# A change to a kernel

A Trainium2 kernel in raw Bass. Each change is traced through the code before it is run; then its result is given, and at the end why.

## The inputs

From the reference program:

~~~python
D_MODEL = 1024
BATCH = 1
SEQ = 1024
DEPTH = 1
DEC_BATCH = 1
DEC_SEQ = 1024
PAST_LEN = 128
MIX_W = D_MODEL
POOL_W = MIX_W // 2
N_POOL = 4
POOL_GROUP = POOL_W // N_POOL
POOL_WINDOWS = (2, 4, 8, 16)
HEAD_DIM = 64
N_HEADS = (MIX_W - POOL_W) // HEAD_DIM
N_KV = 2
GROUP = N_HEADS // N_KV
Q_W = N_HEADS * HEAD_DIM
KV_W = N_KV * HEAD_DIM
IN_W = POOL_W + Q_W + 2 * KV_W
AX_DIM = HEAD_DIM // 2
ROPE_THETA = 10000.0
GRID_W = 64
Q_BLOCK = 128
D_FF = ((8 * D_MODEL // 3 + 255) // 256) * 256
PLE_DIM = 256
EPS = 1e-6
kernel_name = "hybrid_pool_gqa_axial_encoder"
_drawn_inputs = setup_inputs
def setup_inputs(seed: int = 0) -> dict:
    key = jax.random.key(seed)
    ks = jax.random.split(key, 24)
    f32 = jnp.float32
    def nrm(k, shape, scale):
        return jax.random.normal(k, shape, f32) * scale
    def gain(k, shape):
        return 1.0 + 0.05 * jax.random.normal(k, shape, f32)
    return {
        "x_prompt": nrm(ks[0], (BATCH, SEQ, D_MODEL), 1.0),
        "x_sample": nrm(ks[1], (DEC_BATCH, DEC_SEQ, D_MODEL), 1.0),
        "p_prompt": nrm(ks[2], (DEPTH, BATCH, SEQ, PLE_DIM), 1.0),
        "p_sample": nrm(ks[3], (DEPTH, DEC_BATCH, DEC_SEQ, PLE_DIM), 1.0),
        "ln_mix_pre": gain(ks[4], (DEPTH, D_MODEL)),
        "ln_mix_post": gain(ks[5], (DEPTH, D_MODEL)),
        "w_in": nrm(ks[6], (DEPTH, D_MODEL, IN_W), D_MODEL ** -0.5),
        "pool_w": nrm(ks[7], (DEPTH, N_POOL, POOL_GROUP, POOL_GROUP), POOL_GROUP ** -0.5),
        "pool_scale": gain(ks[8], (DEPTH, POOL_W)),
        "q_norm": gain(ks[9], (DEPTH, HEAD_DIM)),
        "k_norm": gain(ks[10], (DEPTH, HEAD_DIM)),
        "w_out": nrm(ks[11], (DEPTH, MIX_W, D_MODEL), MIX_W ** -0.5),
        "ln_ffn_pre": gain(ks[12], (DEPTH, D_MODEL)),
        "ln_ffn_post": gain(ks[13], (DEPTH, D_MODEL)),
        "w_gate": nrm(ks[14], (DEPTH, D_MODEL, D_FF), D_MODEL ** -0.5),
        "w_up": nrm(ks[15], (DEPTH, D_MODEL, D_FF), D_MODEL ** -0.5),
        "w_down": nrm(ks[16], (DEPTH, D_FF, D_MODEL), D_FF ** -0.5),
        "w_ple_proj": nrm(ks[17], (DEPTH, PLE_DIM, D_MODEL), PLE_DIM ** -0.5),
        "w_ple_gate": nrm(ks[18], (DEPTH, D_MODEL, D_MODEL), D_MODEL ** -0.5),
        "b_ple_gate": nrm(ks[19], (DEPTH, D_MODEL), 0.02),
    }
def setup_inputs(seed=0):
    import zlib
    import numpy as np
    out = dict(_drawn_inputs(seed))
    spreads = {}
    factors = {'q_norm': 8.0, 'k_norm': 8.0, 'b_ple_gate': 29.053}
    for name, (base, spread) in spreads.items():
        noise = np.random.default_rng([zlib.crc32(name.encode()), seed]).standard_normal(out[name].shape)
        drawn = base * np.exp(spread * noise) if base else spread * noise
        out[name] = __import__('jax').numpy.asarray(drawn.astype(out[name].dtype))
    for name, factor in factors.items():
        out[name] = (out[name] * factor).astype(out[name].dtype)
    return out
~~~

## The kernel

This version passes the check below. Parts that the changes do not touch are left out, as marked.

~~~python
import itertools
from collections import namedtuple
from contextlib import ExitStack, contextmanager
import numpy as np
import concourse.bass as bass
from concourse import mybir
F32 = mybir.dt.float32
F32R = mybir.dt.float32r
BF16 = mybir.dt.bfloat16
ALU = mybir.AluOpType
ACT = mybir.ActivationFunctionType
AX = mybir.AxisListType
P = 128
D = 1024
SEQ = 1024
NSEQ = 2
KT = D // P
NT = SEQ // P
# ... lines 19 to 34 left out
CH = 512
NCH = NSEQ * SEQ // CH
# ... lines 37 to 42 left out
NJ = DFF // P // 2
# ... lines 44 to 52 left out
        for part in range(len(DPART)):
# ... lines 54 to 56 left out
UNITS = ffn_units()
NU = len(UNITS)
NST = NU * NP
LASTP = len(DPART) - 1
FIRST_OF = {u.fill: u.n for u in reversed(UNITS)}
NG = NJ
# ... lines 63 to 67 left out
EV_OUT = tuple(evict_counts(k) for k in range(3))
# ... lines 69 to 74 left out
def fill_pieces(f):
    nk = UNITS[FIRST_OF[f]].nk
    return [(k, min(2, nk - k)) for k in range(0, nk, 2)]
FILL_USE = {}
PIECES = 0
for _f in (0, 5):
    FILL_USE[_f] = PIECES
    PIECES += NP * len(fill_pieces(_f))
POST_SQ = PIECES
PIECES += KT
# ... lines 85 to 96 stand in the diff
    return 16 * len(range(slot, uses, 3))
class Signal:
    def __init__(self, sem, start=0):
        self.sem, self.base, self.count = sem, start, 0
    def by(self, ins, n=1):
        ins.then_inc(self.sem, n)
# ... lines 103 to 136 left out
def encoder_layer(nc, x, p, ident_d, cos_d, sin_d, edge_d, g_mix_pre, g_mix_post, w_in, pool_w,
                  pool_scale, q_norm, k_norm, w_out, g_ffn_pre, g_ffn_post, w_gate, w_up, w_down,
                  w_proj, w_pgate, b_pgate, y):
    x1t_d = nc.dram_tensor("x1_turned", (NCH, P, KT, CH), F32, kind="Internal").ap()
    h2f_d = nc.dram_tensor("h2_forms", (NSEQ, P, NP, KG, CH), F32, kind="Internal").ap()
    fff_d = nc.dram_tensor("ff_forms", (NSEQ, P, NP, NJ, 2, CH), F32, kind="Internal").ap()
    f_d = nc.dram_tensor("f_turned", (NSEQ, P, KT, SEQ), F32, kind="Internal").ap()
    x2_d = nc.dram_tensor("x2_turned", (NSEQ, P, KT, SEQ), F32, kind="Internal").ap()
    x2s_d = nc.dram_tensor("x2_split", (P, KT, 2, 2, CH), F32, kind="Internal").ap()
    e_d = nc.dram_tensor("e_turned", (NSEQ, P, KT, SEQ), F32, kind="Internal").ap()
    top = ExitStack()
    with top:
        def sem(name):
            return top.enter_context(nc.semaphore(name))
        def sb(stack, name, shape, dt=F32):
            return stack.enter_context(nc.sbuf_tensor(name, shape, dt))
        ps = top.enter_context(nc.psum_tensor("ps", [P, 8, 512], F32))
# ... lines 154 to 156 left out
        gpost2 = sb(top, "gpost2", [P, KT])
# ... lines 158 to 252 left out
        cs3 = sb(s_y, "cs3", [P, SEQ])
        sb(s_y, "gate_raw", [P, 4 * CH])
# ... lines 255 to 261 left out
        sb(s_ring, "ring_front", [P, 2 * 4 * CH])
        xr = sb(s_ring, "xr", [P, 2, SEQ])
        s_ring.close()
        ring = sb(two, "ring", [P, 3, 2, 2, CH], F32R)
        s_praw = ExitStack()
        ptok = sb(s_praw, "ptok", [P, NSEQ, NT, PLE])
        pwraw = sb(s_praw, "pwraw", [P, 2, D])
        s_praw.close()
        ev = sb(two, "ev", [P, 3, 2, CH])
# ... lines 271 to 276 stand in the diff
        s_eo = ExitStack()
        eo = sb(s_eo, "eo", [P, 2, SEQ])
        s_eo.close()
        sumsq = sb(two, "sumsq", [P, SEQ])
        s_sum = ExitStack()
        sumhl = sb(s_sum, "sumhl", [P, 2, CH], F32R)
        s_sum.close()
        rnorm = sb(two, "rnorm", [P, SEQ])
        two.close()
        def acc_tile(b):
            return racc[:, b, KG - 1] if b < NP else rest[:]
        def x2_row(s, k):
            if s == 0:
                return reg[:, k, 0:2] if k < NP else reg[:, 1, 2:4]
            return reg[:, (0, 2, 3, 4, 5, 6)[k], 2:4] if k < 6 else ring[:, k - 6]
        GSLOT = (2 * NU) % 3
# ... lines 293 to 299 stand in the diff
            "x_turned", "ht_hi", "ht_split", "kv_done", "u_done", "q_done", "v_hi", "k_raw",
            "v_split", "u_out", "q_out", "u_turned", "u_stored", "k_stack", "k_turned", "k_stored",
# ... lines 302 to 304 left out
            "xd_in0", "xd_in1", "gains_in", "a_turned", "c_hi", "c_split", "mix_c0", "mix_done",
            "m_sum", "m_root", "mix_read", "x1_ready", "x1_sum", "x1_root", "h2_ready", "x1_turned", "x1_out",
# ... lines 307 to 315 left out
            "g_hi", "g_split", "gate_done", "proj_done", "sig_done", "prod_done", "y_ready",
            "y_turned", "y_out", "y_st0", "y_st1", "x2_hi", "x2_split", "x2_free", "fb_in", "xb_in0", "xb_in1",
            "sq_done0", "fx_done",
            "pads_set")}
        later = {**{f"op_in{i}": ("strip_in" + str(i + 2), 48 if i < 3 else 32) for i in range(6)},
                 "op_in6": ("xd_in0", 16 * NT), "fhi_out0": ("xd_in1", 16 * NT),
                 "fhi_out1": ("x1_stored", 16 * NSEQ * NT), "x2_row": ("raw_in0", 176), "e_out0": ("raw_in1", 176),
# ... lines 323 to 329 stand in the diff
        def at_least(name, n):
            return on(name), later[name][1] + n
# ... lines 332 to 364 left out
        def _(sp):
# ... lines 366 to 463 left out
            def stage_in(use, src):
                if use >= 3:
                    sp.wait_ge(S["stg_free"], use - 2)
                dst = stg[:, use % 3, 0:src.shape[1] * src.shape[2]]
                sp.dma_start(dst.rearrange("p (k n) -> p k n", n=src.shape[2]), src)\
                    .then_inc(S[f"stg_in{use % 3}"], 16)
            def fill_in(f, i):
                s, part = divmod(f, 5)
                if part:
                    k0, nk = DPART0[part - 1], DPART[part - 1]
                    sp.wait_ge(S["step_done"], NP * (FIRST_OF[f] - 1) + i + 1)
                    sp.dma_start(reg[:, i, 0:nk].rearrange("p k e n -> p k (e n)").bitcast(F32),
                                 fff_d[s, :, FORM[i], k0:k0 + nk].rearrange("p k e n -> p k (e n)"))\
                        .then_inc(on(f"op_in{i}"), 16)
# ... lines 478 to 480 left out
            def forms_landed(f):
                s, part = divmod(f, 5)
                pairs = DPART0[part - 1] + DPART[part - 1]
                for k in (1, 2):
                    sp.wait_ge(S[f"ev_out{k}"], 16 * EV_OUT[k][FIRST_OF[5 * s] + pairs])
                sp.wait_ge(S["g11_out"], 16 * (NG * s + pairs))
                for k in range(3):
                    sp.wait_ge(*at_least(f"fhi_out{k}", hi_landed(k, HI_USES * (NG * s + pairs))))
            def ff_rows(u, at, forms, e):
                return fff_d[u.seq, :, at:at + forms, u.j, e, :]
            def hi_out(u, r):
                n = NG * u.seq + u.j
                slot = (HI_USES * n + r) % 3
                if r < 4:
                    sp.wait_ge(S["f_hi"], 4 * n + r + 1)
                else:
                    sp.wait_ge(S["f_lo"], 4 * n + 4)
                at, forms, e = ((0, 1, 0), (3, 2, 0), (1, 2, 0), (5, 2, 0), (5, 2, 1))[r]
                src = fhi[:, slot] if forms == 2 else fhi[:, slot, 0:1]
                sp.dma_start(ff_rows(u, at, forms, e), src.bitcast(F32)).then_inc(on(f"fhi_out{slot}"), 16)
            def lo_out(u, r):
                n = NG * u.seq + u.j
                sp.wait_ge(S["f_lo"], 4 * n + r + 1)
                if r == 0:
                    sp.dma_start(ff_rows(u, 0, 1, 1), g11[:].unsqueeze(1)).then_inc(S["g11_out"], 16)
                else:
                    sp.dma_start(ff_rows(u, (0, 3, 1)[r], 2, 1), ev[:, r]).then_inc(S[f"ev_out{r}"], 16)
            def f_out(u, tile, done, row, half):
# ... lines 509 to 543 stand in the diff
                    sp.wait_ge(S["w_split"], NP * (NU - 1))
                else:
                    sp.wait_ge(S["g_split"], m - 1)
                sp.dma_start(gate_raw(m).rearrange("p (k n) -> p k n", n=P),
                             w_pgate[:, n * P:(n + 1) * P].rearrange("(k p) n -> p k n", p=P))\
                    .then_inc(S[f"ple_in{m % 2}"], 16)
            def x2_in(k):
                if k == KT - 1:
                    sp.wait_ge(S["a_end"], NU - 1)
                    sp.wait_ge(S["step_done"], NP * (NU - 2))
                    sp.wait_ge(*at_least("x2s_out", 32 * KT))
                else:
                    sp.wait_ge(S["step_done"], NP * (NU - 1) + k + 1)
                dst = x2_row(0, k).rearrange("p t e n -> p (t e n)").bitcast(F32)
                sem = on("x2_row") if k == KT - 1 else on(f"op_in{k}")
                sp.dma_start(dst, x2s_d[:, k].rearrange("p t e n -> p (t e n)")).then_inc(sem, 16)
            def e_store(m):
                s, n = divmod(m, KT)
                sp.wait_ge(*at_least("e_done", m + 1))
                sp.dma_start(e_d[s, :, n, :], eo[:, m % 2]).then_inc(on(f"e_out{m % 2}"), 16)
            sp.wait_ge(S["x1_stored"], NSEQ * NT * 16)
            for b in range(2):
                sp.wait_ge(S[f"h2_st{b}"], 32 * NP * NSEQ)
                sp.wait_ge(S[f"xa_in{b}"], (NSEQ * (NT // 2) + 1) * 16)
# ... lines 568 to 580 left out
            for u in UNITS:
                for i in range(NP):
# ... lines 583 to 591 left out
                    if u.n and i == 1:
# ... lines 593 to 596 left out
                        elif before.part == LASTP:
                            f_out(before, 2, "d_end", KG, 0)
                    if u.down and u.part == LASTP and i == 5:
                        f_out(u, 1, "d_sum", KG, 1)
                    if u.down and u.part == LASTP and i == 6:
                        f_out(u, 2, "a_end", 0, 0)
                    if i == 1 and u.n + 1 < NU:
# ... lines 604 to 611 stand in the diff
                    if u.n == NU - 1:
                        x2_in(i - 1 if i else KT - 1)
                    for f, n in FIRST_OF.items():
# ... lines 615 to 624 left out
            def e_in(m):
                s, n = divmod(m, KT)
                if m < 2:
                    sp.wait_ge(S["step_done"], NST)
                    sp.wait_ge(*at_least(f"e_out{m}", 16 * NSEQ * KT // 2))
                else:
                    sp.wait_ge(S["prod_done"], m - 1)
                sp.dma_start(er[:, m % 2], e_d[s, :, n, :]).then_inc(on(f"er_in{m % 2}"), 16)
            def residual_in(m):
                s, n = divmod(m, KT)
# ... lines 635 to 666 stand in the diff
                sp.dma_start(y[s * NT:(s + 1) * NT, :, n * P:(n + 1) * P].rearrange("t p n -> p t n"),
                             yrow[:, m % 2]).then_inc(S[f"y_st{m % 2}"], 16)
# ... lines 669 to 693 stand in the diff
            for b in range(2):
                sp.wait_ge(S[f"y_st{b}"], 16 * KT)
            alone(sp)
        @block.gpsimd
        def _(pool):
            step = Signal(S["step_g"])
            def go(ins):
                step.by(ins)
                pool.wait_ge(step.sem, step.value)
                alone(pool)
# ... lines 704 to 788 left out
            def sums(u, which):
                n = u.n
                s0, s1 = sum_block(u, 0), sum_block(u, 1)
                if which == 0:
# ... lines 793 to 795 left out
                    ins = nc.gpsimd.tensor_tensor(s0, raw_block(u, 0, 0), raw_block(u, 1, 0), ALU.subtract)
                elif which == 1:
# ... lines 798 to 801 left out
                    ins = nc.gpsimd.tensor_tensor(s1, raw_block(u, 1, 1), s0, ALU.subtract)
                elif which == 2:
                    ins = nc.gpsimd.tensor_tensor(raw_block(u, 1, 0), raw_block(u, 1, 0), raw_block(u, 1, 1),
                                                  ALU.add)
                else:
                    pool.wait_ge(S["w_split"], NP * n + 2)
                    ins = nc.gpsimd.tensor_tensor(s1, raw_block(u, 0, 1), s1, ALU.subtract)
                ins.then_inc(S["w_sums"], 1)
            def forms_of(u, which):
                n = NG * u.seq + u.j
                if which == 0:
                    pool.wait_ge(S["ff_done"], 4 * n + 3)
                    ins = nc.gpsimd.tensor_tensor(ev[:, 1, 1], ev[:, 1, 0], ev[:, 2, 0], ALU.subtract)
                elif which == 1:
                    pool.wait_ge(S["t_done"], 4 * n + 1)
                    ins = nc.gpsimd.tensor_tensor(ev[:, 2, 0], ev[:, 2, 0], g11[:], ALU.subtract)
                elif which == 2:
                    pool.wait_ge(S["t_done"], 4 * n + 2)
                    ins = nc.gpsimd.tensor_tensor(ev[:, 2, 1], ev[:, 1, 0], ev[:, 2, 0], ALU.subtract)
                else:
                    pool.wait_ge(S["ff_done"], 4 * n + 4)
                    pool.wait_ge(S["t_done"], 4 * n + 3)
                    ins = nc.gpsimd.tensor_tensor(ev[:, 0, 1], ev[:, 0, 0], ev[:, 2, 1], ALU.subtract)
                ins.then_inc(S["t_done"], 1)
            def add_base(u, which):
                pool.wait_ge(S["b_sum"], u.n + 1)
                t = acc_tile(acc_at(u, (0, 2, 3)[which]))
                nc.gpsimd.tensor_tensor(t, t, ev[:, 0], ALU.add).then_inc(S["acc_sum"], 1)
# ... lines 830 to 833 left out
            for u in UNITS:
                nxt = UNITS[u.n + 1] if u.n + 1 < NU else None
                for i in range(NP):
# ... lines 837 to 847 left out
                    n = row_at(u, i, 2)
                    if n is not None:
                        pool.wait_ge(S["x2_scaled"], n + 1)
# ... lines 851 to 859 stand in the diff
        def _(pe):
            def mm(out, lhs, rhs, start, stop):
                return nc.tensor.matmul(out, lhs, rhs, start=start, stop=stop)
# ... lines 863 to 1087 left out
            def embed_tile(m):
# ... lines 1089 to 1091 left out
                if m == 0:
                    pe.wait_ge(*at_least("ps_split", 1))
                if n >= 2:
                    pe.wait_ge(*at_least("e_done", m - 1))
# ... lines 1096 to 1106 left out
            pe.wait_ge(*at_least("e_done", 2 * KT))
# ... lines 1108 to 1122 left out
                for t in range(NT):
                    last = turn(ps[:, 6 + t // 4, (t % 4) * P:(t % 4 + 1) * P], sig[:, m % 2, t * P:(t + 1) * P])
                last.then_inc(S["y_turned"], 1)
# ... lines 1126 to 1132 stand in the diff
            for n, done in enumerate(("a_end", "b_sum", "c_end", "d_end")):
                pe.wait_ge(S[done], NU)
            pe.wait_ge(S["g_split"], 2)
            for j, k in enumerate(ROWS0):
                if k == KT - 1:
                    pe.wait_ge(*at_least("x2_row", 16))
                else:
                    pe.wait_ge(*at_least(f"op_in{k}", 16 * (2 * len(DPART) + 1)))
# ... lines 1141 to 1143 left out
            for m in range(2, 2 * KT):
                pe.wait_ge(S["g_split"], m + 1)
                pe.wait_ge(S["sig_done"], m - 1)
                for k in range(KT):
# ... lines 1148 to 1154 stand in the diff
                turn_y(m - 1)
            turn_y(2 * KT - 1)
        @block.scalar
        def _(act):
            copy = lambda out, src, **k: nc.scalar.activation(out, src, ACT.Copy, **k)
# ... lines 1160 to 1167 left out
            def square(i, s):
                act.wait_ge(S[f"xa_in{s}"], (g * (NT // 2) + i + 1) * 16)
                nc.scalar.activation(junk_a[:], xs_a[:, s, :], ACT.Square,
                                     accum_out=small[:, s:s + 1]).then_inc(S["x_sum"], 1)
                act.wait_ge(S["x_sum"], g * NT + 2 * i + s + 1)
                root(small[:, s:s + 1], small[:, s:s + 1], D).then_inc(S["x_root"], 1)
            def turned_hi(n, s):
                act.wait_ge(S["x_turned"], n + 1)
                act.wait_ge(S["q_done"], n + 1)
                copy(ht[:, s, 0].rearrange("p k n -> p (k n)"), pair(0)).then_inc(S["ht_hi"], 1)
# ... lines 1178 to 1180 left out
            with act.Fori(0, NSEQ) as g:
                stages[act] = (g, 0)
                def strip(k):
                    src, landed = strip_place(k)
                    act.wait_ge(S[landed], strips_landed(g, k))
                    if k < KT:
                        ins = copy(win[:, 0, k, :], src, scale=gin[:, k:k + 1])
                    elif k < KT + 4:
                        ins = copy(wout_a[:, 0, k - KT, :], src)
                    else:
                        ins = copy(wout_b[:, 0, k - KT - 4, :], src)
# ... lines 1192 to 1342 left out
            def fill_hi(f, i):
# ... lines 1344 to 1346 left out
                for n, (k, size) in enumerate(fill_pieces(f)):
                    use = FILL_USE[f] + i * len(fill_pieces(f)) + n
# ... lines 1349 to 1351 left out
                    if f == 5 and k == 2:
                        act.wait_ge(S[("d_sum", "a_end", "c_end", "d_end")[i % 4]], u.n - (1 if i < 4 else 0))
                    copy(reg[:, i, k:k + size, 0, :],
                         stg[:, use % 3, 0:size * CH].rearrange("p (k n) -> p k n", n=CH)).then_inc(S["op_hi"], 1)
            def silu(u, which):
# ... lines 1357 to 1363 left out
                else:
                    act.wait_ge(S[("d_sum", "c_end", "d_end")[which - 1]], u.n + 1)
                    out = src = ev[:, (1, 2, 0)[which - 1], 0]
                nc.scalar.activation(out, src, ACT.Silu).then_inc(S["silu"], 1)
            def ff_hi(u, r):
                n = NG * u.seq + u.j
                use = HI_USES * n + r
                slot = use % 3
                act.wait_ge(*at_least(f"fhi_out{slot}", hi_landed(slot, use)))
                if use >= 3 and (use - 3) % HI_USES < 4:
                    act.wait_ge(S["f_lo"], 4 * ((use - 3) // HI_USES) + (use - 3) % HI_USES + 1)
                if r == 0:
                    act.wait_ge(S["ff_done"], 4 * n + 1)
                    copy(fhi[:, slot, 0], g11[:]).then_inc(S["f_hi"], 1)
                    return
                act.wait_ge(S["t_done"], 4 * n + (3, 3, 4)[r - 1])
                copy(fhi[:, slot].rearrange("p x n -> p (x n)"), ev[:, (1, 2, 0)[r - 1]].rearrange("p x n -> p (x n)"))\
                    .then_inc(S["f_hi"], 1)
            def middle(u):
                act.wait_ge(S["step_done"], NP * u.n + 1)
                act.wait_ge(S["d_end"], u.n)
                act.wait_ge(S["ev_out0"], 16 * EV_OUT[0][u.n])
                act.wait_ge(S["f_lo"], 4 * (NG * (u.seq + 1) if u.down else NG * u.seq + u.j))
                act.wait_ge(S["acc_sum"], POOL_ADDS[u.n])
# ... lines 1388 to 1393 stand in the diff
                    act.wait_ge(S[f"stg_in{use % 3}"], 16 * (use // 3 + 1))
                    nc.scalar.activation(stg[:, use % 3, :], stg[:, use % 3, :], ACT.Square).then_inc(S["f_sq"], 1)
# ... lines 1396 to 1406 stand in the diff
                act.wait_ge(*at_least(f"e_out{m % 2}", 16 * (m // 2)))
                copy(eo[:, m % 2], pair(4 * s + 2 * (m % 2))).then_inc(on("e_done"), 1)
            def tokens_hi(s):
                act.wait_ge(S["pp_turned"], s + 1)
                for k in range(2):
                    last = copy(pturn[:, s, 0, k], pair(4 * s + 2 * k))
                last.then_inc(S["pp_hi"], 1)
            def tile_hi(m):
                if m == 0:
                    for k in range(3):
                        act.wait_ge(*at_least(f"fhi_out{k}", hi_landed(k, HI_USES * NG * NSEQ)))
                    act.wait_ge(S["g11_out"], 16 * NG * NSEQ)
                    act.wait_ge(S["x2_out"], 16 * KT)
                    act.wait_ge(*at_least("x2s_out", 32 * KT))
# ... lines 1421 to 1428 stand in the diff
            weights_hi(0)
            for st in range(-4, NST + 1):
                u, i = UNITS[min(max(st, 0) // NP, NU - 1)], st % NP
# ... lines 1432 to 1450 left out
                if inside and u.down and u.part == 0 and i == 5:
                    act.wait_ge(S["step_done"], NP * u.n + 5)
                    copy(acc_tile(acc_at(u, 1)).rearrange("p x n -> p (x n)"), pair(0)).then_inc(S["a_end"], 1)
# ... lines 1454 to 1464 left out
                if inside and u.n == NU - 1 and i in (2, 4):
                    tile_hi(i // 2 - 1)
            def y_rows(m):
                b = m % 2
                act.wait_ge(S["y_turned"], m + 1)
# ... lines 1470 to 1476 stand in the diff
                if m >= 2:
# ... lines 1478 to 1499 stand in the diff
            step = Signal(S["step_v"])
            V = nc.vector
            def go(ins):
                step.by(ins)
                dve.wait_ge(step.sem, step.value)
# ... lines 1505 to 1513 left out
            def head_sums(src, h, done):
                a = tmp_a[:, 0:h, :]
                go(V.tensor_tensor(a, src, src, ALU.mult))
                V.tensor_reduce(small[:, 6:6 + h], a, AX.X, ALU.add).then_inc(done, 1)
# ... lines 1518 to 1529 left out
            def norm(n, s):
                dve.wait_ge(S["x_root"], n + 1)
# ... lines 1532 to 1677 left out
            def fill_lo(fill, i):
                pieces = fill_pieces(fill)
                for n, (k, size) in enumerate(pieces):
                    use = FILL_USE[fill] + i * len(pieces) + n
# ... lines 1682 to 1685 left out
                    dve.sem_inc(S["stg_free"], 1)
# ... lines 1687 to 1748 left out
                V.tensor_tensor(flat(out), flat(base), pair(6), ALU.add).then_inc(S["d_end"], 1)
# ... lines 1750 to 1759 left out
            def ff_lo(u, r):
                n = NG * u.seq + u.j
                slot = (HI_USES * n + r) % 3
# ... lines 1763 to 1771 left out
                if r == 3:
                    use = HI_USES * n + 4
                    dve.wait_ge(*at_least(f"fhi_out{use % 3}", hi_landed(use % 3, use)))
                    dve.wait_ge(S["f_lo"], 4 * n + 2)
                    out = flat(fhi[:, use % 3])
                V.tensor_tensor(out, src, f(flat(fhi[:, slot])), ALU.subtract).then_inc(S["f_lo"], 1)
            def sum_halves(t, out):
                go(V.tensor_copy(out[:, 0], sumsq[:, t * CH:(t + 1) * CH]))
                V.tensor_tensor(out[:, 1], sumsq[:, t * CH:(t + 1) * CH], f(out[:, 0]), ALU.subtract)\
                    .then_inc(S["sum_split"], 1)
            def norm_step(u, i):
                r = norm_at(u, i)
                n, odd = divmod(r - SQ_AT - 2, 2)
                if 0 <= n < KT and not odd:
                    use = POST_SQ + n
                    dve.wait_ge(S["f_sq"], n + 1)
# ... lines 1788 to 1791 left out
                    dve.sem_inc(S["stg_free"], 1)
                if r in SPLIT_AT:
                    t = SPLIT_AT.index(r)
                    dve.wait_ge(S["sum_done"], t)
                    sum_halves(t, sumhl)
                if INV_AT <= r < INV_AT + 4:
                    dve.wait_ge(S["sum_root"], 1)
                    part = rnorm[:, (r - INV_AT) * 256:(r - INV_AT + 1) * 256]
                    go(V.reciprocal(part, part))
                n = row_at(u, i, 1)
                if n is not None:
                    dve.wait_ge(S["stg_in0"], 16 * (slot_uses(0, PIECES) + n + 1))
                    V.scalar_tensor_tensor(out=stg[:, 0], in0=stg[:, 0], scalar=gpost2[:, n:n + 1], in1=rnorm[:],
                                           op0=ALU.mult, op1=ALU.mult).then_inc(S["x2_scaled"], 1)
                n = row_at(u, i, 3)
                if n is not None:
                    dve.wait_ge(S["x2_hi"], n + 1)
                    V.tensor_tensor(stg[:, 1].bitcast(F32R), stg[:, 0], stg[:, 2], ALU.subtract)\
# ... lines 1810 to 1816 stand in the diff
                for k in range(2):
                    last = V.tensor_tensor(pturn[:, s, 1, k], pair(4 * s + 2 * k), f(pturn[:, s, 0, k]), ALU.subtract)
                last.then_inc(S["pp_split"], 1)
            dve.wait_ge(*at_least("ps_hi", 1))
            V.tensor_tensor(psp[:, 1], pwraw[:], f(psp[:, 0]), ALU.subtract).then_inc(on("ps_split"), 1)
            tokens_lo(0)
            weights_lo(0)
            for st in range(-4, NST + 1):
# ... lines 1825 to 1861 left out
                if inside and u.n == NU - 1 and i in (2, 4):
                    tile_lo(i // 2 - 1)
            def y_sum(m):
                t = sig[:, m % 2]
                dve.wait_ge(S["sig_done"], m + 1)
                dve.wait_ge(*at_least(f"er_in{m % 2}", 16 * (m // 2 + 1)))
                V.tensor_tensor(t, t, er[:, m % 2], ALU.mult).then_inc(S["prod_done"], 1)
# ... lines 1869 to 1910 stand in the diff
    row, col = (t // GRID_W).astype(np.float32), (t % GRID_W).astype(np.float32)
    ax = HD // 2
# ... lines 1913 to 1948 left out
~~~

## The check

Each version is built for the chip and then run in the instruction-level simulator with its race detector on. The run must end, and the outputs must be finite and agree with the reference within bounds. A version can fail by a data race, a semaphore race, a deadlock, NaN or inf, wrong values, a read of memory that it has not written, or a refusal by the build. The simulator fills memory that was never written with NaN and refuses most reads of bytes that still belong to an earlier tile.

## Change 1, to the kernel above

~~~diff
--- before.py
+++ after.py
@@ -85,12 +85,14 @@
 FILL_PIECE = {0: 0, 5: NP * len(fill_pieces(0))}
 def slot_uses(slot, uses):
     return len(range(slot, uses, 3))
-SQ_AT, SPLIT_AT, TOKENS_AT, ROOT_AT, INV_AT, ROW_AT, ROW_STEPS = 7, (24, 26), (25, 27), 28, 29, 33, 5
+SQ_AT, SPLIT_AT, TOKENS_AT, ROOT_AT, INV_AT, ROW_AT, ROW_STEPS = 7, (23, 25), (25, 27), 28, 29, 33, 5
 def norm_at(u, i):
     return NP * u.j + i if u.seq == 1 and not u.down else -1
 def row_at(u, i, phase):
     n, r = divmod(norm_at(u, i) - ROW_AT - phase, ROW_STEPS)
     return n if r == 0 and 0 <= n < KT else None
+def row_loads(slot, n):
+    return len(range(slot, KT, 6)) + n // 3 + 1
 ROWS0 = (KT - 1,) + tuple(range(KT - 1))
 HI_USES = 5
 def hi_landed(slot, uses):
@@ -271,6 +273,10 @@
         s_gsp = ExitStack()
         gsp = sb(s_gsp, "gsp", [P, 3, 2, KT * P], F32R)
         s_gsp.close()
+        s_cs4 = ExitStack()
+        sb(s_cs4, "gsp_front", [P, 2 * 2 * KT * P])
+        cs45 = sb(s_cs4, "cs45", [P, 2, SEQ])
+        s_cs4.close()
         fhi = sb(two, "fhi", [P, 3, 2, CH], F32R)
         g11 = sb(two, "g11", [P, CH])
         stg = sb(two, "stg", [P, 3, 2 * CH])
@@ -293,7 +299,9 @@
         def gate_raw(n):
             return wraw[:, GSLOT, (n % 2) * 2 * CH:(n % 2 + 1) * 2 * CH]
         def chain_slot(n):
-            return ev[:, n] if n < 3 else cs3[:].rearrange("p (t n) -> p t n", t=2)
+            return ev[:, n] if n < 3 else (cs3[:] if n == 3 else cs45[:, n - 4]).rearrange("p (t n) -> p t n", t=2)
+        def gate_slot(m):
+            return m if m < 3 else m % 2
         S = {n: sem(n) for n in (
             "first_in", "raw_in0", "raw_in1", "strip_in2", "strip_in3", "strip_in4", "strip_in5", "strip_in6",
             "strip_in7", "strip_hi", "strip_split", "xa_in0", "xa_in1", "x_sum", "x_root", "k_sums", "k_root", "q_sums", "q_root", "h_ready",
@@ -323,7 +331,9 @@
                  "e_out1": ("xa_in1", 16 * (NSEQ * (NT // 2) + 1)), "cs_in0": ("xb_in0", 0), "cs_in1": ("xb_in1", 0),
                  "cs_in2": ("first_in", 32), "cs_in3": ("pw_raw", 16), "er_in0": ("fb_in", 0),
                  "er_in1": ("x2_free", 0), "x2s_out": ("x1_sum", NSEQ * NT), "e_done": ("x1_root", NSEQ * NT),
-                 "cs_out0": ("c_hi", NSEQ * NT), "cs_out1": ("c_split", NSEQ * NT), "ps_hi": ("a_turned", NSEQ * NT),
+                 "cs_in4": ("h2_ready", NSEQ * NT), "cs_in5": ("m_sum", NSEQ * NT),
+                 "cs_out0": ("c_hi", NSEQ * NT), "cs_out1": ("c_split", NSEQ * NT), "cs_out2": ("x_root", NSEQ * NT + 1),
+                 "ps_hi": ("a_turned", NSEQ * NT),
                  "ps_split": ("mix_read", NSEQ * NT), "fhi_out2": ("xa_in0", 16 * (NSEQ * (NT // 2) + 1))}
         def on(name):
             return S[later[name][0]]
@@ -509,35 +519,6 @@
                 sp.wait_ge(S[done], u.n + 1)
                 sp.dma_start(f_d[u.seq, :, row + 2 * u.q:row + 2 * u.q + 2, half * CH:(half + 1) * CH],
                              ev[:, tile]).then_inc(S[f"ev_out{tile}"], 16)
-            def norm_in(u, i):
-                n, odd = divmod(norm_at(u, i) - SQ_AT, 2)
-                if 0 <= n < KT and not odd:
-                    if n == 0:
-                        for k in range(3):
-                            sp.wait_ge(S[f"ev_out{k}"], 16 * EV_OUT[k][FIRST_OF[5]])
-                    stage_in(POST_SQ + n, f_d[0, :, n, :].rearrange("p (t n) -> p t n", t=2))
-                n = row_at(u, i, 0)
-                if n is not None:
-                    if n:
-                        sp.wait_ge(S["x2_out"], 16 * n)
-                        sp.wait_ge(*at_least("x2s_out", 32 * n))
-                    else:
-                        sp.wait_ge(S["stg_free"], PIECES)
-                    sp.dma_start(stg[:, 0], f_d[0, :, n, :]).then_inc(S["stg_in0"], 16)
-                    sp.dma_start(stg[:, 1].rearrange("p (c n) -> p c n", c=2),
-                                 x1t_d[0:2, :, n, :].rearrange("c p n -> p c n")).then_inc(S["stg_in1"], 16)
-                n = row_at(u, i, 3)
-                if n is not None:
-                    sp.wait_ge(S["x2_sum"], n + 1)
-                    sp.dma_start(x2_d[0, :, n, :], stg[:, 0]).then_inc(S["x2_out"], 16)
-                n = row_at(u, i, 4)
-                if n is not None:
-                    sp.wait_ge(S["x2_hi"], n + 1)
-                    sp.dma_start(x2s_d[:, n, :, 0, :], stg[:, 2].rearrange("p (t n) -> p t n", t=2))\
-                        .then_inc(on("x2s_out"), 16)
-                    sp.wait_ge(S["x2_split"], n + 1)
-                    sp.dma_start(x2s_d[:, n, :, 1, :], stg[:, 1].rearrange("p (t n) -> p t n", t=2))\
-                        .then_inc(on("x2s_out"), 16)
             def gate_in(m):
                 n = m % KT
                 if m < 2:
@@ -604,8 +585,6 @@
                         weights_in(UNITS[u.n + 1], 1)
                     if i == 5 and u.n + 2 < NU:
                         weights_in(UNITS[u.n + 2], 0)
-                    if norm_at(u, i) >= 0:
-                        norm_in(u, i)
                     if u.n == NU - 2 and i == 5:
                         gate_in(0)
                         gate_in(1)
@@ -635,32 +614,8 @@
                 if m >= 2:
                     sp.wait_ge(S["y_ready"], m - 1)
                 if s:
-                    sp.wait_ge(*at_least(f"cs_out{n % 2}", 16 * (n // 2 + 1)))
+                    sp.wait_ge(*at_least(f"cs_out{n % 3}", 16 * (n // 3 + 1)))
                 sp.dma_start(xr[:, m % 2], x2_d[s, :, n, :]).then_inc(S[f"xr_in{m % 2}"], 16)
-            def square_in(n):
-                if n >= 4:
-                    sp.wait_ge(S["sq_done0"], n - 3)
-                else:
-                    for k in range(3):
-                        sp.wait_ge(S[f"ev_out{k}"], 16 * EV_OUT[k][NU])
-                    sp.wait_ge(S["d_end"], NU)
-                sp.dma_start(chain_slot(n % 4), f_d[1, :, n, :].rearrange("p (t n) -> p t n", t=2))\
-                    .then_inc(on(f"cs_in{n % 4}"), 16)
-            def row_in(n):
-                a = 2 * (n % 2)
-                if n >= 2:
-                    sp.wait_ge(*at_least(f"cs_out{n % 2}", 16 * (n // 2)))
-                    sp.wait_ge(S["x2_split"], KT + n - 1)
-                else:
-                    sp.wait_ge(S["sq_done0"], KT)
-                sp.dma_start(chain_slot(a), f_d[1, :, n, :].rearrange("p (t n) -> p t n", t=2))\
-                    .then_inc(on(f"cs_in{a}"), 16)
-                sp.dma_start(chain_slot(a + 1), x1t_d[2:4, :, n, :].rearrange("c p n -> p c n"))\
-                    .then_inc(on(f"cs_in{a + 1}"), 16)
-            def row_out(n):
-                sp.wait_ge(S["x2_sum"], KT + n + 1)
-                sp.dma_start(x2_d[1, :, n, :].rearrange("p (t n) -> p t n", t=2), chain_slot(2 * (n % 2)))\
-                    .then_inc(on(f"cs_out{n % 2}"), 16)
             def y_store(m):
                 s, n = divmod(m, KT)
                 sp.wait_ge(S["y_out"], m + 1)
@@ -669,25 +624,12 @@
             for m in range(2):
                 e_in(m)
                 residual_in(m)
-            for n in range(4):
-                square_in(n)
             for m in range(2 * KT):
                 if m + 3 < 2 * KT:
                     gate_in(m + 3)
-                if m == 0:
-                    for n in range(4, KT):
-                        square_in(n)
-                if m == 2:
-                    row_in(0)
-                    row_in(1)
                 if m and m + 1 < 2 * KT:
                     e_in(m + 1)
                     residual_in(m + 1)
-                if 4 <= m < KT:
-                    for n in (2 * (m - 4), 2 * (m - 4) + 1):
-                        row_out(n)
-                        if n + 2 < KT:
-                            row_in(n + 2)
                 if m:
                     y_store(m - 1)
             y_store(2 * KT - 1)
@@ -851,9 +793,9 @@
                         pool.wait_ge(S["stg_in1"], 16 * (slot_uses(1, PIECES) + n + 1))
                         nc.gpsimd.tensor_tensor(stg[:, 0], stg[:, 0], stg[:, 1], ALU.add).then_inc(S["x2_sum"], 1)
             for n in range(KT):
-                a = 2 * (n % 2)
+                a = 2 * (n % 3)
                 pool.wait_ge(S["x2_scaled"], KT + n + 1)
-                pool.wait_ge(*at_least(f"cs_in{a + 1}", 16 * (2 + n // 2 + 1)))
+                pool.wait_ge(*at_least(f"cs_in{a + 1}", 16 * row_loads(a + 1, n)))
                 nc.gpsimd.tensor_tensor(chain_slot(a), chain_slot(a), chain_slot(a + 1), ALU.add)\
                     .then_inc(S["x2_sum"], 1)
         @block.tensor
@@ -1126,7 +1068,7 @@
             def gate_row(m, k, first, last):
                 for t in range(2):
                     for r, (a, e) in enumerate(((0, 0), (0, 1), (1, 0))):
-                        done = mm(ps[:, 2 * (m % 2) + t, :], gsp[:, m % 3, a, k * P:(k + 1) * P],
+                        done = mm(ps[:, 2 * (m % 2) + t, :], gsp[:, gate_slot(m), a, k * P:(k + 1) * P],
                                   x2_row(m // KT, k)[:, t, e], first and r == 0, last and r == 2)
                 if last:
                     done.then_inc(S["gate_done"], 1)
@@ -1148,7 +1090,7 @@
                     if m == KT:
                         pe.wait_ge(S["x2_split"], KT + k + 1)
                     gate_row(m, k, k == 0, k == KT - 1)
-                if m == 2:
+                if m == 3:
                     for t in range(2):
                         pe.wait_ge(S["sum_split"], 3 + t)
                         token_sums(t, sumhl, 4 + t)
@@ -1388,6 +1330,14 @@
                 copy(ev[:, 0].rearrange("p x n -> p (x n)"), pair(0)).then_inc(S["a_mid"], 1)
             def norm_step(u, i):
                 r = norm_at(u, i)
+                n, odd = divmod(r - SQ_AT, 2)
+                if 0 <= n < KT and not odd:
+                    use = POST_SQ + n
+                    act.wait_ge(S["stg_free"], use - 2)
+                    if n == 0:
+                        for k in range(3):
+                            act.wait_ge(S[f"ev_out{k}"], 16 * EV_OUT[k][FIRST_OF[5]])
+                    act.dma_start(stg[:, use % 3], f_d[0, :, n, :]).then_inc(S[f"stg_in{use % 3}"], 16)
                 n, odd = divmod(r - SQ_AT - 1, 2)
                 if 0 <= n < KT and not odd:
                     use = POST_SQ + n
@@ -1396,11 +1346,30 @@
                 if r == ROOT_AT:
                     act.wait_ge(S["sum_done"], 2)
                     root(rnorm[:], pair(2), D).then_inc(S["sum_root"], 1)
+                n = row_at(u, i, 4)
+                if n is not None:
+                    act.wait_ge(S["x2_hi"], n + 1)
+                    act.dma_start(x2s_d[:, n, :, 0, :], stg[:, 2].rearrange("p (t n) -> p t n", t=2))\
+                        .then_inc(on("x2s_out"), 16)
+                    act.wait_ge(S["x2_split"], n + 1)
+                    act.dma_start(x2s_d[:, n, :, 1, :], stg[:, 1].rearrange("p (t n) -> p t n", t=2))\
+                        .then_inc(on("x2s_out"), 16)
+                n = row_at(u, i, 0)
+                if n is not None:
+                    if n:
+                        act.wait_ge(S["x2_out"], 16 * n)
+                        act.wait_ge(*at_least("x2s_out", 32 * n))
+                    else:
+                        act.wait_ge(S["stg_free"], PIECES)
+                    act.dma_start(stg[:, 0], f_d[0, :, n, :]).then_inc(S["stg_in0"], 16)
+                    act.dma_start(stg[:, 1].rearrange("p (c n) -> p c n", c=2),
+                                  x1t_d[0:2, :, n, :].rearrange("c p n -> p c n")).then_inc(S["stg_in1"], 16)
                 n = row_at(u, i, 3)
                 if n is not None:
                     act.wait_ge(S["x2_sum"], n + 1)
                     act.wait_ge(*at_least("x2s_out", 32 * n))
                     copy(stg[:, 2].bitcast(F32R), stg[:, 0]).then_inc(S["x2_hi"], 1)
+                    act.dma_start(x2_d[0, :, n, :], stg[:, 0]).then_inc(S["x2_out"], 16)
             def e_tile(m):
                 s = m // KT
                 act.wait_ge(S["proj_done"], m + 1)
@@ -1421,8 +1390,8 @@
                     act.wait_ge(S["f_lo"], 4 * NG * NSEQ)
                 act.wait_ge(S[f"ple_in{m % 2}"], 16 * (m // 2 + 1))
                 if m >= 3:
-                    act.wait_ge(S["gate_done"], m - 2)
-                copy(gsp[:, m % 3, 0], gate_raw(m)).then_inc(S["g_hi"], 1)
+                    act.wait_ge(S["gate_done"], m - 1)
+                copy(gsp[:, gate_slot(m), 0], gate_raw(m)).then_inc(S["g_hi"], 1)
             act.wait_ge(S["p_in"], 16 * (1 + NSEQ))
             copy(psp[:, 0], pwraw[:]).then_inc(on("ps_hi"), 1)
             tokens_hi(0)
@@ -1470,7 +1439,46 @@
                 if m >= 2:
                     act.wait_ge(S[f"y_st{b}"], 16 * (m // 2))
                 copy(yrow[:, b].rearrange("p t n -> p (t n)"), pair(6)).then_inc(S["y_out"], 1)
-            tile_hi(2)
+            def square_in(n):
+                if n < 6:
+                    for k in range(3):
+                        act.wait_ge(S[f"ev_out{k}"], 16 * EV_OUT[k][NU])
+                    act.wait_ge(S["d_end"], NU)
+                    act.wait_ge(S["f_lo"], 4 * NG * NSEQ)
+                else:
+                    act.wait_ge(S["sq_done0"], n - 5)
+                act.dma_start(chain_slot(n % 6), f_d[1, :, n, :].rearrange("p (t n) -> p t n", t=2))\
+                    .then_inc(on(f"cs_in{n % 6}"), 16)
+            def square(n):
+                act.wait_ge(*at_least(f"cs_in{n % 6}", 16 * (n // 6 + 1)))
+                t = chain_slot(n % 6)
+                nc.scalar.activation(t, t, ACT.Square).then_inc(S["f_sq"], 1)
+            def row_in(n):
+                a = 2 * (n % 3)
+                if n >= 3:
+                    act.wait_ge(*at_least(f"cs_out{n % 3}", 16 * (n // 3)))
+                    act.wait_ge(S["x2_split"], KT + n - 2)
+                else:
+                    act.wait_ge(S["sq_done0"], KT)
+                act.dma_start(chain_slot(a), f_d[1, :, n, :].rearrange("p (t n) -> p t n", t=2))\
+                    .then_inc(on(f"cs_in{a}"), 16)
+                act.dma_start(chain_slot(a + 1), x1t_d[2:4, :, n, :].rearrange("c p n -> p c n"))\
+                    .then_inc(on(f"cs_in{a + 1}"), 16)
+            def row_hi(n):
+                act.wait_ge(S["x2_sum"], KT + n + 1)
+                act.dma_start(x2_d[1, :, n, :].rearrange("p (t n) -> p t n", t=2), chain_slot(2 * (n % 3)))\
+                    .then_inc(on(f"cs_out{n % 3}"), 16)
+                copy(x2_row(1, n)[:, :, 0], chain_slot(2 * (n % 3))).then_inc(S["x2_hi"], 1)
+            for n in range(4):
+                square_in(n)
+            for n in range(4):
+                square(n)
+            square_in(6)
+            square_in(7)
+            square_in(4)
+            square_in(5)
+            for n in range(4, KT):
+                square(n)
             for m in range(2 * KT):
                 n = m % KT
                 act.wait_ge(S["gate_done"], m + 1)
@@ -1478,22 +1486,26 @@
                     act.wait_ge(S["y_turned"], m - 1)
                 nc.scalar.activation(sig[:, m % 2], pair(2 * (m % 2)), ACT.Sigmoid,
                                      bias=bgate[:, n:n + 1]).then_inc(S["sig_done"], 1)
-                if m + 3 < 2 * KT:
-                    tile_hi(m + 3)
-                if m < 2:
-                    for k in range(4 * m, 4 * m + 4):
-                        act.wait_ge(*at_least(f"cs_in{k % 4}", 16 * (m + 1)))
-                        t = chain_slot(k % 4)
-                        nc.scalar.activation(t, t, ACT.Square).then_inc(S["f_sq"], 1)
+                if m == 0:
+                    tile_hi(2)
+                elif m + 2 < 2 * KT:
+                    tile_hi(m + 2)
                 if m == 2:
+                    row_in(0)
+                    row_in(1)
+                if m == 3:
                     act.wait_ge(S["sum_done"], 4)
                     root(rnorm[:], pair(4), D).then_inc(S["sum_root"], 1)
+                    row_in(2)
+                if 4 <= m < KT:
+                    for k in (2 * m - 7, 2 * m - 6):
+                        if 3 <= k < KT:
+                            row_in(k)
                 if m:
                     y_rows(m - 1)
                 if 4 <= m < KT:
                     for k in (2 * (m - 4), 2 * (m - 4) + 1):
-                        act.wait_ge(S["x2_sum"], KT + k + 1)
-                        copy(x2_row(1, k)[:, :, 0], chain_slot(2 * (k % 2))).then_inc(S["x2_hi"], 1)
+                        row_hi(k)
             y_rows(2 * KT - 1)
         @block.vector
         def _(dve):
@@ -1810,7 +1822,7 @@
                         .then_inc(S["x2_split"], 1)
             def tile_lo(m):
                 dve.wait_ge(S["g_hi"], m + 1)
-                V.tensor_tensor(gsp[:, m % 3, 1], gate_raw(m), f(gsp[:, m % 3, 0]), ALU.subtract)\
+                V.tensor_tensor(gsp[:, gate_slot(m), 1], gate_raw(m), f(gsp[:, gate_slot(m), 0]), ALU.subtract)\
                     .then_inc(S["g_split"], 1)
             def tokens_lo(s):
                 dve.wait_ge(S["pp_hi"], s + 1)
@@ -1869,42 +1881,41 @@
                 dve.wait_ge(S["prod_done"], m + 1)
                 dve.wait_ge(S[f"xr_in{m % 2}"], 16 * (m // 2 + 1))
                 V.tensor_tensor(t, t, xr[:, m % 2], ALU.add).then_inc(S["y_ready"], 1)
-            tile_lo(2)
+            both = lambda t: t[:].rearrange("p (t n) -> p t n", t=2)
+            for k in range(KT):
+                t = chain_slot(k % 6)
+                dve.wait_ge(S["f_sq"], KT + k + 1)
+                if k == 0:
+                    ins = V.tensor_copy(both(sumsq), t)
+                else:
+                    dve.wait_ge(S["sq_done0"], k)
+                    ins = V.tensor_tensor(both(sumsq), both(sumsq), t, ALU.add)
+                ins.then_inc(S["sq_done0"], 1)
             for m in range(2 * KT):
+                if m == 0:
+                    tile_lo(2)
+                elif m + 2 < 2 * KT:
+                    tile_lo(m + 2)
                 y_sum(m)
-                if m + 3 < 2 * KT:
-                    tile_lo(m + 3)
-                if m < 2:
-                    for k in range(4 * m, 4 * m + 4):
-                        t = chain_slot(k % 4)
-                        both = sumsq[:].rearrange("p (t n) -> p t n", t=2)
-                        dve.wait_ge(S["f_sq"], KT + k + 1)
-                        if k == 0:
-                            ins = V.tensor_copy(both, t)
-                        else:
-                            dve.wait_ge(S["sq_done0"], k)
-                            ins = V.tensor_tensor(both, both, t, ALU.add)
-                        ins.then_inc(S["sq_done0"], 1)
-                    if m == 1:
-                        dve.wait_ge(S["sq_done0"], KT)
-                        for t in range(2):
-                            dve.wait_ge(S["sum_done"], 2 + t)
-                            sum_halves(t, sumhl)
-                if m in (2, 3):
+                if m == 0:
+                    dve.wait_ge(S["sq_done0"], KT)
+                    sum_halves(0, sumhl)
+                if m == 3:
+                    dve.wait_ge(S["sum_done"], 3)
+                    sum_halves(1, sumhl)
+                if m == 4:
                     dve.wait_ge(S["sum_root"], 2)
-                    part = rnorm[:, (m - 2) * CH:(m - 1) * CH]
-                    go(V.reciprocal(part, part))
+                    go(V.reciprocal(rnorm[:], rnorm[:]))
                 if 4 <= m < KT:
                     for k in (2 * (m - 4), 2 * (m - 4) + 1):
-                        a = 2 * (k % 2)
+                        a = 2 * (k % 3)
                         t = chain_slot(a)
-                        dve.wait_ge(*at_least(f"cs_in{a}", 16 * (2 + k // 2 + 1)))
-                        V.scalar_tensor_tensor(out=t, in0=t, scalar=gpost2[:, k:k + 1],
-                                               in1=rnorm[:].rearrange("p (t n) -> p t n", t=2),
+                        dve.wait_ge(*at_least(f"cs_in{a}", 16 * row_loads(a, k)))
+                        V.scalar_tensor_tensor(out=t, in0=t, scalar=gpost2[:, k:k + 1], in1=both(rnorm),
                                                op0=ALU.mult, op1=ALU.mult).then_inc(S["x2_scaled"], 1)
                     for k in (2 * (m - 4), 2 * (m - 4) + 1):
                         dve.wait_ge(S["x2_hi"], KT + k + 1)
-                        V.tensor_tensor(x2_row(1, k)[:, :, 1], chain_slot(2 * (k % 2)), f(x2_row(1, k)[:, :, 0]),
+                        V.tensor_tensor(x2_row(1, k)[:, :, 1], chain_slot(2 * (k % 3)), f(x2_row(1, k)[:, :, 0]),
                                         ALU.subtract).then_inc(S["x2_split"], 1)
 def rope_tables():
     t = np.arange(SEQ)
~~~

### Trace

1. The diff, in order.
 - Constants: `SPLIT_AT` goes from (24, 26) to (23, 25). `row_loads` is new.
 - SBUF: `cs45` [P, 2, SEQ] is laid behind `gsp_front`, over the `gsp` bytes.
 - `chain_slot` grows to six slots, 4 and 5 in `cs45`. `gate_slot(m)` is m below 3, else m % 2.
 - Semaphore aliases: `cs_in4`, `cs_in5`, `cs_out2` are added on `h2_ready`, `m_sum`, `x_root`.
 - SP: `norm_in`, `square_in`, `row_in`, `row_out` go. `residual_in` waits on `cs_out{n % 3}`.
 - Pool: chain slots 2 * (n % 3), waits by `row_loads`.
 - PE: `gsp[:, gate_slot(m)]`; token sums at m == 3.
 - Act: issues the norm, square and row DMAs, does all eight squares before the gate loop, and prepares tile m + 2 instead of m + 3.
 - DVE: the eight sums move before the loop; `tile_lo(2)` moves to m == 0; the split and reciprocal moments move.

2. The `cs45` bytes. `gsp` is [P, 3, 2, 1024] of 4 bytes, 24 KiB per partition, 8 KiB per slot. `gsp_front` is 2*2*1024 floats, 16 KiB. So `cs45[:, 0]` is exactly `gsp[:, 2, 0]`, and `cs45[:, 1]` is `gsp[:, 2, 1]`. The total does not grow. The same range later holds `fhi` (12 KiB), `g11` (2 KiB) and `stg` (12 KiB), so bytes 16 to 24 KiB lie in `stg`.

3. Are the `stg` users finished when `square_in(4)` loads? It waits for `ev_out`, `d_end` and `f_lo` only. But Act ran `tile_hi(0)` earlier, with `S["x2_out"], 16 * KT` and `x2s_out, 32 * KT`. These are the last reads of `stg`, on the same queue, before the loads are issued. Closed by these two waits.

4. The moved norm DMAs. `act.wait_ge(S["stg_free"], use - 2)` replaces the guard of `stage_in`. For a row, Act waits `x2_sum` n + 1 before both the copy and the store, `x2_hi` and `x2_split` before the two split stores, and `x2_out` 16n with `x2s_out` 32n before the next load. DVE's split at phase 3 needs only `x2_hi`, so Act at phase 4 finds it. No cycle.
 With `SPLIT_AT` 23, the eighth square sum falls at r = 7 + 2 + 14 = 23, printed ahead of the split in the same call. Whether that sum is waited for before `dve.sem_inc(S["stg_free"], 1)` is in lines left out.

5. Load counts. Slots 0 and 1 take squares 0, 6 and 1, 7, so two loads; slots 2 to 5 take one. `row_loads(0, 0)` = 2 + 0 + 1 = 3, `row_loads(4, 2)` = 1 + 0 + 1 = 2, `row_loads(0, 6)` = 2 + 2 + 1 = 5. Each matches the number of DMAs up to that row. The slot is reloaded only after its earlier wait chain, so one DMA per semaphore is in flight. Closed.

6. Gate slots. Tile 3 goes into slot 1 (after tile 1, `gate_done` 2 = m - 1), tile 4 into slot 0 (waits 3, needs 1), tile 5 into slot 1 (after tile 3, waits 4), tile 15 into slot 1 (after tile 13, waits 14). DVE's lower half follows `g_hi`. Slot 2 holds tile 2 only. `row_in(2)` loads slot 4 at Act's m == 3, after `gate_done` 4, so tile 2 is read. Closed by that wait.

7. Who orders the first takeover, from chain slot 4 to tile 2? The writer on Act is, at m == 0, `tile_hi(2)`, which is `copy(gsp[:, gate_slot(m), 0], gate_raw(m))` with slot 2: the bytes of `chain_slot(4)`. The earlier reader is DVE, sum k = 4: `V.tensor_tensor(both(sumsq), both(sumsq), t, ALU.add)` with `t = chain_slot(4)`, signalled as `sq_done0` 5.
 Act's waits up to the copy: `square_in(6)` waits `sq_done0` 1, `square_in(7)` waits 2, `square_in(4)` and `(5)` wait nothing of `sq_done0`. `square(4)` to `square(7)` wait `cs_in`. The loop at m = 0 waits `gate_done` 1; the `y_turned` wait does not apply. `tile_hi(2)` waits `ple_in0` 32; its `gate_done` wait begins at m = 3.
 So Act knows of two finished sums, and the fifth is needed.

8. Could another engine carry the order? After its last step loop DVE runs the eight sums, then `tile_lo(2)`, whose first line is `dve.wait_ge(S["g_hi"], m + 1)`, that is 3, which this very copy raises. So the only signals DVE sends between sum 4 and the copy are on `sq_done0`, 5 to 8. The printed waits on that semaphore are Act's `square_in` and `row_in` and DVE's own.
 `gate_done` 1 comes from PE after `g_split` 2, the row loads and the accumulations, all from before the sums. `ple_in0` 32 comes from `gate_in(2)`, which waits `g_split` 1; its call site is left out, but SP's `square_in` and `row_in`, which waited on `sq_done0`, are removed. No path exists in the printed code.

9. Does the engines' pacing close it? Act still does squares 5, 6, 7 and a sigmoid after square 4, so DVE may well have read the slot. But the engines run independently: the Trainium skill's architecture overview says they synchronise only through semaphores. DVE could still be at k = 4 when the copy starts. The old order had no such overlay, since tile 2 and the chain slots did not share bytes. It is an unordered write after read on SBUF.
 The other half, `gsp[:, 2, 1]` over `chain_slot(5)`, is written by DVE itself after its sum k = 5; k = 7 waited `sq_done0` 7, so that read has ended. Act's in-place square 5 is ordered by `f_sq`. Closed.

10. Deadlock around the later moments. DVE raises `sum_split` 3 at m = 0. PE reaches the token sums after `gate_row(3)`; `sum_done` 3 follows, DVE at m = 3 waits for it after `tile_lo(5)`, whose `tile_hi(5)` needs `gate_done` 4, raised before the token sums. Then `sum_split` 4, `sum_done` 4, Act's root, `y_rows(2)`. `y_sum(3)` needs `er_in1` and `xr_in1`, which SP issues at its m = 2 after `y_store(0)`. No cycle.
 `sumhl` shares bytes with `rnorm`; root writes after `sum_done` 4, the reciprocal at m = 4 follows `sum_root` 2. Closed.

11. `eo` also lies over `sumsq`, and the sums no longer follow `er_in0`. The moments of `e_tile` are left out; sequence 0's norm writes the same `sumsq` earlier, but nothing is rested on this.

12. Weighing. The fault of steps 7 and 8 is certain as a missing order on every schedule: Act's write of `gsp[:, 2, 0]` against DVE's read of `chain_slot(4)`. No hang or build fault was found ahead of it. The values would probably come out right, but the race detector is on. The forecast is a data race in SBUF between the scalar and vector engines, at the copy of gate tile 2.

Verdict before the run: it fails with a data race (chance of passing: 6 in 100).

### Result

The version failed with a data race.

~~~text
RaceCondition: Single-core race (core 0)
WRITE(gsp) without proper synchronization with prior op READ(cs45) which is DVE instruction #1731, but this WRITE is only synchronized with DVE instructions through #1728.
Prior Instruction I-21601 : DVE TensorTensor wait:S[sq_done0]>=4 out=[dt.float32@sumsq_set:[[1024, 128], [1, 1024]]] in=[dt.float32@sumsq_set:[[1024, 128], [1, 1024]], dt.float32@cs45_set:[[2048, 128], [1, 1024]]] op=AluOpType.add  update:S[sq_done0]++1
Current Instruction I-17593 : ACT Activation wait:S[ple_in0]>=32 out=[dt.float32r@gsp_set+4096:[[6144, 128], [1, 1024]]] in=[dt.float32@wraw_set+2048:[[6144, 128], [1, 1024]], 0, 1, 0] func=ActivationFunctionType.Copy  update:S[g_hi]++1
~~~

## Trying a fix

Steps 7 and 8 found this: DVE #1731 is sum k = 4, reading `cs45[:, 0]`; Act's synchronization through #1728 is `sq_done0` 2 from `square_in(7)`; the racing write is `tile_hi(2)` at `gsp` offset 4096. Act needs `sq_done0` 5 before that copy.

~~~diff
--- before.py
+++ after.py
@@ -1488,4 +1488,5 @@
                                      bias=bgate[:, n:n + 1]).then_inc(S["sig_done"], 1)
                 if m == 0:
+                    act.wait_ge(S["sq_done0"], 5)
                     tile_hi(2)
                 elif m + 2 < 2 * KT:
~~~

Count 5 arrives only after sum 4 has read the slot, so the copy follows it. DVE runs all eight sums before `tile_lo(2)`, and Act has issued all eight squares, so the wait closes no cycle. Counts 6 to 8 are ordered after 5. The lower half is already ordered by DVE's wait for 7. A hidden fault in the later row chain or a left-out semaphore base remains possible, but a pass is likelier. Chance of passing: 82 in 100.

The patched version passed the check.

The run confirms that the one wait before `tile_hi(2)` closes the race and leaves no deadlock in the simulator; the patched version was not run on a chip. It cures the fault with the exact count needed, and holds the copy, with what stands behind it on Act's queue, until sum k = 4 has ended. The wait could also stand before the gate loop, where it would hold the first sigmoid too.

## Why change 1 failed

The deciding rule is in the Trainium skill's architecture overview: engines are ordered only through semaphores, and unsynchronised access to the same memory is a real hazard. Before the change these lines needed no such wait, because the chain slots lay in `ev` and `cs3`, outside `gsp`. A chip would be exposed too: a late sum would add gate weights.

The trace in hindsight. The forecast of a data race was right, and steps 7 and 8 decided it: "Act knows of two finished sums, and the fifth is needed". The layout of step 2, on which they rest, recounts correctly. In step 2, "later" holds for the order of allocation only: in time `fhi`, `g11` and `stg` are used before `gsp`. Step 4 left the guard of the eighth square sum open, and step 11 the overlay of `eo` on `sumsq`; both rested on left-out lines. The patched version passed, so in the simulator both doubts close, as does the deadlock question of step 10. The remark in step 12 that the values would probably come out right is a guess that no run tested.

To carry over. When a change lays a new buffer over a slot of an existing one, list for each part of the overlay, each time the bytes change hands, the last reads and writes by every engine and DMA. Then check that the next write is ordered after each of them, by a wait on that access's own semaphore for a high enough count, by a chain of other waits or, after the same engine's own compute, by an explicit drain.
